# A change to a kernel

A Trainium2 kernel in raw Bass. Each change is traced through the code before it is run; then its result is given, and at the end why.

## The inputs

From the reference program:

~~~python
D_MODEL = 1024
BATCH = 1
SEQ = 512
DEPTH = 2
MEM_LEN = 256
HEAD_DIM = 64
N_SB_HEADS = 12
N_MEM_HEADS = 4
DIL_GROUPS = ((128, 1), (512, 4), (2048, 16))
HEADS_PER_GROUP = 4
N_DIL_HEADS = HEADS_PER_GROUP * len(DIL_GROUPS)
SB_WIDTH = N_SB_HEADS * HEAD_DIM
MEM_WIDTH = N_MEM_HEADS * HEAD_DIM
DIL_WIDTH = N_DIL_HEADS * HEAD_DIM
D_FF = 2816
CONV_WIDTH = 3
Q_BLOCK = 128
N_A_LAYERS = DEPTH // 2
N_B_LAYERS = DEPTH - N_A_LAYERS
EPS = 1e-6
ALIBI_MAX_BIAS = 8.0
kernel_name = "yoco_stickbreaking_dilated_hybrid"
_drawn_inputs = setup_inputs
def setup_inputs(seed: int = 0) -> dict:
    key = jax.random.key(seed)
    ks = jax.random.split(key, 24)
    def w(k, shape, fan_in):
        return jax.random.normal(k, shape, jnp.float32) * fan_in ** -0.5
    def gain(k, shape):
        return 1.0 + 0.02 * jax.random.normal(k, shape, jnp.float32)
    na, nb = N_A_LAYERS, N_B_LAYERS
    return {
        'x': jax.random.normal(ks[0], (BATCH, SEQ, D_MODEL), jnp.float32),
        'mem': jax.random.normal(ks[1], (BATCH, MEM_LEN, D_MODEL), jnp.float32),
        'a_norm_attn': gain(ks[2], (na, D_MODEL)),
        'a_w_in': w(ks[3], (na, D_MODEL, 3 * SB_WIDTH + MEM_WIDTH), D_MODEL),
        'a_w_out': w(ks[4], (na, SB_WIDTH + MEM_WIDTH, D_MODEL), SB_WIDTH + MEM_WIDTH),
        'a_norm_mem': gain(ks[5], (na, D_MODEL)),
        'a_w_mem_kv': w(ks[6], (na, D_MODEL, 2 * MEM_WIDTH), D_MODEL),
        'a_norm_ffn': gain(ks[7], (na, D_MODEL)),
        'a_ffn_up': w(ks[8], (na, D_MODEL, 2 * D_FF), D_MODEL),
        'a_ffn_conv': w(ks[9], (na, CONV_WIDTH, 2 * D_FF), CONV_WIDTH),
        'a_ffn_down': w(ks[10], (na, D_FF, D_MODEL), D_FF),
        'kv_norm': gain(ks[11], (D_MODEL,)),
        'w_kv_shared': w(ks[12], (D_MODEL, 2 * DIL_WIDTH), D_MODEL),
        'b_norm_attn': gain(ks[13], (nb, D_MODEL)),
        'b_w_in': w(ks[14], (nb, D_MODEL, DIL_WIDTH + MEM_WIDTH), D_MODEL),
        'b_w_out': w(ks[15], (nb, DIL_WIDTH + MEM_WIDTH, D_MODEL), DIL_WIDTH + MEM_WIDTH),
        'b_norm_mem': gain(ks[16], (nb, D_MODEL)),
        'b_w_mem_kv': w(ks[17], (nb, D_MODEL, 2 * MEM_WIDTH), D_MODEL),
        'b_norm_ffn': gain(ks[18], (nb, D_MODEL)),
        'b_ffn_up': w(ks[19], (nb, D_MODEL, 2 * D_FF), D_MODEL),
        'b_ffn_conv': w(ks[20], (nb, CONV_WIDTH, 2 * D_FF), CONV_WIDTH),
        'b_ffn_down': w(ks[21], (nb, D_FF, D_MODEL), D_FF),
        'final_norm': gain(ks[22], (D_MODEL,)),
    }
def setup_inputs(seed=0):
    import zlib
    import numpy as np
    out = dict(_drawn_inputs(seed))
    spreads = {}
    factors = {'a_norm_attn': 3.927,
     'a_norm_mem': 8.0,
     'a_norm_ffn': 3.849,
     'kv_norm': 8.0,
     'b_norm_attn': 8.0,
     'b_norm_mem': 8.0,
     'b_norm_ffn': 4.824,
     'final_norm': 2.828}
    for name, (base, spread) in spreads.items():
        noise = np.random.default_rng([zlib.crc32(name.encode()), seed]).standard_normal(out[name].shape)
        drawn = base * np.exp(spread * noise) if base else spread * noise
        out[name] = __import__('jax').numpy.asarray(drawn.astype(out[name].dtype))
    for name, factor in factors.items():
        out[name] = (out[name] * factor).astype(out[name].dtype)
    return out
~~~

## The kernel

This version passes the check below. Parts that the changes do not touch are left out, as marked.

~~~python
from contextlib import ExitStack
import numpy as np
import concourse.bass as bass
from concourse import mybir
F32 = mybir.dt.float32
F32R = mybir.dt.float32r
ALU = mybir.AluOpType
ACT = mybir.ActivationFunctionType
AX_X = mybir.AxisListType.X
P = 128
T = 512
D = 1024
KT = D // P
TT = T // P
M = 256
DH = 64
PAIRS = 6
MH = 4
# ... lines 19 to 23 left out
BIG = 1e30
RAW = 3
# ... lines 26 to 30 left out
N_ATA = 10
# ... lines 32 to 34 left out
N_QMB = 102
N_ATB = 104
N_OUTB = 122
N_UPB = 130
# ... lines 39 to 47 stand in the diff
    c = np.zeros((P, C_ALL), np.float32)
    p = np.arange(P)[:, None]
    q = np.arange(P)[None, :]
# ... lines 51 to 57 stand in the diff
    c[:, C_D0:C_D0 + 2 * P] = np.where((delta >= 0) & (delta <= P), -delta, -BIG)
    c[:, C_D1:C_D1 + P] = np.where(p >= q, -4.0 * (p - q), -BIG)
    c[:, C_D2:C_D2 + P] = np.where((p >= q) & ((p - q) % 4 == 0), -4.0 * (p - q), -BIG)
    for r in range(4):
        c[:, C_E + r * P:C_E + (r + 1) * P] = q == 4 * (p % 32) + r
# ... lines 63 to 65 left out
def build(nc, x, mem, a_norm_attn, a_w_in, a_w_out, a_norm_mem, a_w_mem_kv, a_norm_ffn, a_ffn_up, a_ffn_conv,
          a_ffn_down, kv_norm, w_kv_shared, b_norm_attn, b_w_in, b_w_out, b_norm_mem, b_w_mem_kv, b_norm_ffn,
          b_ffn_up, b_ffn_conv, b_ffn_down, final_norm, cst, out):
    ctx = ExitStack()
    with ctx:
        def sb(name, shape, dt=F32):
            return ctx.enter_context(nc.sbuf_tensor(name, shape, dt))
# ... lines 73 to 79 stand in the diff
        raw = sb("raw", [P, RAW, D])
        w_hi = sb("w_hi", [P, SPLIT, D], F32R)
        w_lo = sb("w_lo", [P, SPLIT, D], F32R)
        bm = sb("bm", [P, 2560], F32R)
        ar = sb("ar", [P, 22528], F32R)
        af = sb("af", [P, 4096])
        gains = sb("gains", [P, 56])
        conv = sb("conv", [P, 6 * 44])
        rT = sb("rT", [P, T])
# ... lines 89 to 113 stand in the diff
        qmB = ar[:, 0:2048].rearrange("p (s f t) -> p s f t", s=2, f=2)
        pmTB = ar[:, 4096:6144].rearrange("p (s k t) -> p s k t", s=2, k=2)
        qkB = [t.rearrange("p (x s t) -> p x s t", x=2, s=2) for t in
               (ar[:, 8192:10240], ar[:, 0:2048], ar[:, 8192:10240], bm[:, 0:2048], ar[:, 8192:10240], bm[:, 0:2048])]
        pT = [(ar[:, 10240:10752], ar[:, 10752:11264]), (oT_hi[:, 5, :], oT_lo[:, 5, :])]
        vB = ar[:, 19456:22528].rearrange("p (g s k f) -> p g s k f", g=3, s=2, k=TT)
        act_hi = ar[:, 0:11264].rearrange("p (k t) -> p k t", k=FT)
        act_lo = ar[:, 11264:22528].rearrange("p (k t) -> p k t", k=FT)
        wx_hi = ar[:, 0:4096].rearrange("p (i d) -> p i d", i=DX)
# ... lines 123 to 135 left out
        ze = af[:, 1024:2048].rearrange("p (b t) -> p b t", b=2)
        spf = af[:, 2048:3072].rearrange("p (b t) -> p b t", b=2)
        wf = af[:, 3072:4096].rearrange("p (b t) -> p b t", b=2)
# ... lines 139 to 164 left out
        ld_id, ld_cst, ld_g, ld_cw = (sem(n) for n in ("ld_id", "ld_cst", "ld_g", "ld_cw"))
        ld_mem = [sem(f"ld_mem_rows{t}") for t in range(2)]
        gain_tr, m_newton, m_norm_act, x_copied = (sem(n) for n in ("gain_tr", "m_newton", "m_norm_act", "x_copied"))
        ld_x = [sem(f"ld_x_cols{hf}") for hf in range(2)]
        raw_full = [sem(f"raw_full{i}") for i in range(RAW)]
        hi_done, lo_done = sem("hi_done"), sem("lo_done")
        tile_done = sem("tile_done")
        evicted = sem("evicted")
        cr_ready, tab_tr, tab_ready = sem("cr_ready"), sem("tab_tr"), sem("tab_ready")
        m_sq, m_var, m_exp, m_norm, m_tr, ym_hi, ym_lo = (sem(n) for n in ("m_sq", "m_var", "m_exp", "m_norm", "m_tr", "ym_hi", "ym_lo"))
        x_tr, h_ready, yhi, ylo, sq_done, ss_add = (sem(n) for n in ("x_tr", "h_ready", "yhi", "ylo", "sq_done", "ss_add"))
        ss_done, r_guess, r_ready = sem("ss_done"), sem("r_guess"), sem("r_ready")
        act_self, dve_self = sem("act_self"), sem("dve_self")
# ... lines 178 to 184 stand in the diff
            "z_done", "ln_done", "sp_max", "sp_acc", "sp_hi", "sp_lo", "cum_done", "w_exp", "wt_hi", "wt_lo", "av_done",
            "o_hi", "o_ev"))
        f_done = sem("f_done")
        tap_done, conv_half, conv_done, silu_done, prod_done, act_hi_done, act_lo_done, down_done = (sem(n) for n in (
            "tap_done", "conv_half", "conv_done", "silu_done", "prod_done", "act_hi_done", "act_lo_done", "down_done"))
        sc_done, bmax, bexp, co_gather, co_diff, co_exp, co_spread, co_back, scaled, bt_done, pt_hi, pt_lo, bav = (
            sem(n) for n in ("sc_done", "bmax", "bexp", "co_gather", "co_diff", "co_exp", "co_spread", "co_back",
                             "scaled", "bt_done", "pt_hi", "pt_lo", "bav"))
        o_mm, o_sum = sem("o_mm"), sem("o_sum")
        oa_mm, oa_sum = sem("oa_mm"), sem("oa_sum")
        ld_gf, h_tr, h_moved = sem("ld_gf"), sem("h_tr"), sem("h_moved")
        fin_mm, fin_x, fin_var, fin_sq, fin_guess, fin_out, stored = (sem(n) for n in (
            "fin_mm", "fin_x", "fin_var", "fin_sq", "fin_guess", "fin_out", "stored"))
        selfcount = {"act": 0, "dve": 0}
        def tokens(ap, residues):
            return ap.rearrange("p (i r) -> p r i", r=4) if residues else by_tile(ap)
        def by_tile(ap):
# ... lines 202 to 221 stand in the diff
            return ap.rearrange("p k (h d) -> p k h d", h=2)
        def sp_at(a, hp):
            return (1536 + 512 * hp, 768 + 384 * hp, 384 * hp + P, 384 * hp)[a]
        SEQ_A = [("F", 0, 3), ("C", 0), ("F", 3, 7), ("N", 0), ("F", 7, 11), ("B", 0), ("F", 11, 12), ("C", 1),
                 ("F", 12, 15), ("N", 1), ("F", 15, 18), ("D", 0), ("F", 18, 19), ("B", 1), ("C", 2), ("F", 19, 23),
# ... lines 227 to 234 stand in the diff
            if g == 0:
                base = hp * 7 * P
                return [(base, P)] + [(base + P + 2 * P * (i - 1), 2 * P) for i in (1, 2, 3)]
            base = 14 * P + (g - 1) * 8 * P + hp * 4 * P
            return [(base + P * i, P) for i in range(4)]
        BATCHES = []
        for hp in range(2):
# ... lines 242 to 250 left out
        SEQ_B = [("P", 0, 0, 0, 3), ("C", 4), ("P", 0, 0, 3, 5), ("N", 4), ("P", 0, 0, 5, 8), ("P", 0, 1, 0, 5),
# ... lines 252 to 273 left out
                 ("O", 6, 4), ("O", 6, 6), ("O", 7, 0), ("A", 1, 6), ("T", 1, 7), ("O", 7, 2), ("O", 7, 4),
# ... lines 275 to 278 left out
                 ("O", 14, 3), ("O", 14, 5), ("O", 15, 7), ("O", 15, 1), ("O", 15, 3), ("O", 15, 5)]
        def nb(jj, s):
            return N_ATB + B_TILES.index((jj, s))
        def pt_buffer(jp, b):
# ... lines 283 to 295 stand in the diff
        def half_queries(hf):
            return slice(hf * T // 2, (hf + 1) * T // 2)
        POOL_LOW = (1, 2)
# ... lines 299 to 303 left out
        h_blk = af[:, 0:4096].rearrange("p (c t k q) -> p c t k q", c=4, t=TT, k=KT)
# ... lines 305 to 356 left out
        def _(sp):
# ... lines 358 to 360 left out
            def load(n, m, src):
                if m >= RAW:
                    sp.wait_ge(lo_done, n - (RAW - 1))
                dst = raw[:, m % RAW, :]
                if len(src.shape) == 3:
                    dst = dst.rearrange("p (k f) -> p k f", k=src.shape[1])
# ... lines 367 to 394 left out
            for n in range(N_UPA):
# ... lines 396 to 399 left out
                if n == N_QMA + 3:
                    sp.wait_ge(x_tr, KT)
                    sp.dma_start(cst_nat, cst[:, 0:C_R]).then_inc(ld_cst, 16)
                    sp.dma_start(cs[:, 2 * P:C_ALL - CS_FROM], cst[:, CS_FROM + 2 * P:C_ALL]).then_inc(ld_cst, 16)
# ... lines 404 to 412 left out
            sp.wait_ge(stored, 16 * 2 * TT)
        @block.gpsimd
        def _(pool):
            def squares(e):
                for k in range(KT):
# ... lines 418 to 421 left out
                    if k == 0:
                        if e == 0:
                            pool.wait_ge(tab_tr, 1)
                        else:
                            pool.wait_ge(ss_done, e)
                        ins = nc.gpsimd.tensor_copy(ss[:], sq[:, 0, :])
# ... lines 428 to 434 stand in the diff
                pool.wait_ge(hi_done, n + 1)
                pool.wait_ge(lo_done, n)
                nc.gpsimd.tensor_tensor(w_lo[:, n % SPLIT, :], raw[:, n % RAW, :], w_hi[:, n % SPLIT, :].bitcast(F32),
# ... lines 438 to 472 stand in the diff
        @block.scalar
        def _(act):
            def link(ins):
                selfcount["act"] += 1
                ins.then_inc(act_self, 1)
                act.wait_ge(act_self, selfcount["act"])
            def ring(n, m=None, turn=0):
# ... lines 480 to 483 left out
                nc.scalar.activation(w_hi[:, m % SPLIT, :], raw[:, m % RAW, :], ACT.Copy).then_inc(hi_done, 1)
            def absorb(e, k):
# ... lines 486 to 488 left out
                nc.scalar.activation(y_hi[:, k, :], hT[:, k, :], ACT.Copy, scale=gain(g, k)).then_inc(yhi, 1)
                if c >= 2:
                    act.wait_ge(ss_add, c - 1)
                nc.scalar.activation(sq[:, k % 2, :], hT[:, k, :], ACT.Square).then_inc(sq_done, 1)
            def high_x(k):
                act.wait_ge(x_tr, k + 1)
                nc.scalar.activation(y_hi[:, k, :], banks[4 + k % 2][:], ACT.Copy, scale=gain(G_A, k)).then_inc(yhi, 1)
                if k % 2:
                    nc.scalar.activation(hT[:, k, :], banks[4 + k % 2][:], ACT.Copy).then_inc(x_copied, 1)
            def square_x(k):
# ... lines 499 to 504 left out
                nc.scalar.activation(sq[:, k % 2, :], hT[:, k, :], ACT.Square).then_inc(sq_done, 1)
            def rms(e):
                act.wait_ge(ss_done, e + 1)
                link(nc.scalar.activation(newt, TR[:], ACT.Ln, scale=-1.0 / D, bias=st[:, 200:201]))
                nc.scalar.activation(rT[:], newt, ACT.Exp, scale=-0.5).then_inc(r_guess, 1)
            def v_high(iv, dst, src):
                act.wait_ge(vt_tr, iv + 1)
                nc.scalar.activation(dst, src, ACT.Copy).then_inc(v_hi, 1)
            def qk_high(i, dst, l=0):
                act.wait_ge(kq_f, i + 1)
                nc.scalar.activation(dst, qkfs[l], ACT.Copy).then_inc(kq_hi, 1)
# ... lines 516 to 524 left out
            nc.scalar.activation(st[:, 6:8], st[:, 2:4], ACT.Exp, scale=-0.5).then_inc(m_exp, 1)
            act.wait_ge(gain_tr, 1)
            link(nc.scalar.activation(gains[:], TAB[:, 0:56], ACT.Copy))
            def mem_high(i):
# ... lines 529 to 533 left out
                nc.scalar.activation(ym[:, l, 0, k, :], MT[k], ACT.Copy, scale=gain((G_MA, G_MB)[l], k)).then_inc(ym_hi, 1)
            ring(0)
            act.wait_ge(m_newton, 1)
            nc.scalar.activation(m_nat[:, 1, :], m_nat[:, 1, :], ACT.Copy, scale=st[:, 7:8]).then_inc(m_norm_act, 1)
# ... lines 538 to 546 left out
            for n in range(8):
# ... lines 548 to 551 left out
                if f < 2:
                    nc.scalar.activation(km[l][:, 0, f, :], banks[n % 2][:, 0:M], ACT.Copy).then_inc(km_hi, 1)
# ... lines 554 to 561 left out
                if n == 2:
                    act.wait_ge(tab_tr, 1)
                    nc.scalar.activation(conv[:], TR[:, 0:264], ACT.Copy).then_inc(tab_ready, 1)
# ... lines 565 to 572 left out
            def mem_pt_high(i):
# ... lines 574 to 576 left out
                for kt in range(2):
                    nc.scalar.activation(pmTs[i // MH][:, 0, kt, :], banks[4 + kt][:], ACT.Copy).then_inc(mpt_hi, 1)
            def mem_o_high(i):
                f, hf = divmod(i % MH, 2)
                act.wait_ge(mav, i + 1)
# ... lines 582 to 588 stand in the diff
                    j, s = divmod(n - N_ATA, 3)
# ... lines 590 to 596 stand in the diff
            rms(0)
            qk_high(0, qm[:, 0, 0, :])
# ... lines 599 to 605 stand in the diff
                     "F": lambda *span: fill_events(span)}[op](*a)
            def out_event_a(q, k):
                u, x = divmod(q, KT)
                if k == OUT_KS_A[u][-1]:
                    if x % 2:
# ... lines 611 to 643 stand in the diff
                def tile(c, n, m, turn, f):
                    if not (isinstance(n, int) and n == n_up):
                        ring(n + 2, m + 2, turn)
                    act.wait_ge(evicted, n + 1 - 22 * l)
                    nc.scalar.activation(cb[:, m % 2, :], ub[:, m % 2, :], ACT.Copy, scale=f).then_inc(tap_done, 1)
                def pair(q, n, m, turn, fa, fg):
# ... lines 650 to 656 left out
                    nc.scalar.activation(act_hi[:, q - FT * l, :] if isinstance(q, int) else
                                         act_hi[:, bass.ds(q - FT * l, 1), :], prod, ACT.Copy).then_inc(act_hi_done, 1)
# ... lines 659 to 674 left out
                for i in range(DX):
# ... lines 676 to 678 left out
                    nc.scalar.activation(wx_hi[:, i, :], raw[:, n % RAW, :], ACT.Copy).then_inc(hi_done, 1)
                if l == 0:
                    for n in (N_QMB, N_QMB + 1):
                        act.wait_ge(raw_full[n % RAW], 16 * (n // RAW + 1))
                        act.wait_ge(tile_done, n_dn + DK + n % SPLIT - 1)
                        nc.scalar.activation(w_hi[:, n % SPLIT, :], raw[:, n % RAW, :], ACT.Copy).then_inc(hi_done, 1)
# ... lines 685 to 759 left out
        def _(dve):
            def link(ins):
                selfcount["dve"] += 1
                ins.then_inc(dve_self, 1)
                dve.wait_ge(dve_self, selfcount["dve"])
# ... lines 765 to 887 left out
            def pair_v_low(j):
                v_low(4 + j, vv_heads(j, 1), vv_heads(j, 0), by_head(pair_v_bank(j)))
                dve.wait_ge(v_lo, 4 + j + 1)
                nc.vector.engine_nop().then_inc(evicted, 1)
            def fill_events(fill):
                for n in finished(fill):
                    j, s = divmod(n - N_ATA, 3)
                    if s < 2:
                        qk_float(2 + 2 * j + s, n, (QSCALE, 1.0)[s])
                    else:
                        dve.wait_ge(tile_done, n + 1)
                        dve.wait_ge(vt_tr, 4 + j)
                        nc.vector.tensor_tensor(vTs[0], banks[n % 2][:], rT[:], ALU.mult).then_inc(vt_ready, 1)
                    ring(n + 2)
                    if s < 2:
                        qk_low(2 + 2 * j + s, qk[:, j % 2, s, 1, :], qk[:, j % 2, s, 0, :])
# ... lines 904 to 914 left out
            def out_event_a(q, k):
                u, x = divmod(q, KT)
                n = N_OUTA + q // 2
                if k != OUT_KS_A[u][-1]:
                    return
                if x % 2:
                    dve.wait_ge(tile_done, n + 1)
                else:
                    dve.wait_ge(oa_mm, q // 2 + 1)
                if u:
                    dve.wait_ge(oa_sum, q)
                nc.vector.tensor_tensor(hT[:, x, :], hT[:, x, :], banks[x % 2][:], ALU.add).then_inc(oa_sum, 1)
                dve.wait_ge(oa_sum, q + 1)
                if u:
                    nc.vector.engine_nop().then_inc(h_ready, 1)
                if x % 2:
                    nc.vector.engine_nop().then_inc(evicted, 1)
                if u and x:
                    absorb_low(1, x - 1)
                if x % 2:
# ... lines 935 to 972 stand in the diff
                    if m >= N_UPA + 2:
                        dve.wait_ge(tap_done, c - 1)
                    u, o = ub[:, m % 2, :], cb[:, m % 2, :]
                    nc.vector.tensor_tensor(u, banks[m % 2][:], rT[:], ALU.mult).then_inc(evicted, 1)
# ... lines 977 to 979 left out
                    nc.vector.scalar_tensor_tensor(out=o[:, 1:T], in0=u[:, 0:T - 1], scalar=taps[1], in1=o[:, 1:T],
                                                   op0=ALU.mult, op1=ALU.add).then_inc(conv_half, 1)
                    dve.wait_ge(conv_half, c + 1)
                    nc.vector.scalar_tensor_tensor(out=o[:, 2:T], in0=u[:, 0:T - 2], scalar=taps[0], in1=o[:, 2:T],
                                                   op0=ALU.mult, op1=ALU.add).then_inc(conv_done, 1)
                def pair(q, n, m, col):
# ... lines 986 to 989 left out
                    nc.vector.tensor_tensor(prod, cb[:, 0, :], sg, ALU.mult).then_inc(prod_done, 1)
                    dve.wait_ge(act_hi_done, q + 1)
                    k = slice(q - FT * l, q - FT * l + 1) if isinstance(q, int) else bass.ds(q - FT * l, 1)
                    nc.vector.tensor_tensor(act_lo[:, k, :], prod, act_hi[:, k, :].bitcast(F32),
                                            ALU.subtract).then_inc(act_lo_done, 1)
# ... lines 995 to 1002 left out
                for j in range(2, 6):
                    ring(n_dn + j)
                    if l == 1:
                        dve.wait_ge(act_lo_done, 2 * FT)
                        for k in (2 * j - 4, 2 * j - 3):
                            nc.vector.transpose(h_blk[:, :, :, k, :].rearrange("p c t q -> p t c q"),
                                                hT[:, k, :].rearrange("p (t c q) -> p t c q", t=TT, c=4)).then_inc(h_tr, 1)
# ... lines 1010 to 1012 left out
                for i in range(DX):
# ... lines 1014 to 1016 left out
                    nc.vector.tensor_tensor(wx_lo[:, i, :], raw[:, n % RAW, :], wx_hi[:, i, :].bitcast(F32),
                                            ALU.subtract).then_inc(lo_done, 1)
                if l == 0:
                    ring(N_QMB)
                    ring(N_QMB + 1)
                    added = 0
                    for what, k in Y_B:
                        while added < min(k + 2, KT) and what == "y":
                            if added < KT - 1:
                                dve.wait_ge(f_done, added + 1)
# ... lines 1027 to 1063 left out
            def scores(jj):
                jp, g = divmod(jj, 3)
                for hp in range(2):
# ... lines 1067 to 1079 left out
                    dst = own0[:, 0, hp, :] if g == 0 else nmax[:, g, hp, :]
                    nc.vector.tensor_scalar(dst, smax, -1.0, None, ALU.mult).then_inc(bmax, 1)
                    dve.wait_ge(bmax, 2 * jj + hp + 1)
            def coefficients(jp):
# ... lines 1084 to 1089 left out
                for g in range(3):
                    ins = nc.vector.tensor_tensor(coef[:, g], nmin, nmax[:, g], ALU.subtract)
# ... lines 1092 to 1107 left out
            def scale_weights(jp, b):
                g, hp, blocks, _ = BATCHES[b]
# ... lines 1110 to 1182 left out
        def _(pe):
            mm = nc.tensor.matmul
            def steps(n, m, ks, y, y_ready=None, width=T):
                bank = banks[m % 2][:, 0:width]
# ... lines 1187 to 1225 left out
            def v_transpose(iv, count):
                pe.wait_ge(vt_ready_of(iv)[0], vt_ready_of(iv)[1])
                src = m_vT if count == 2 else vTs[iv >= 10]
                dst = banks[(N_ATA + 3 * (iv - 4) + 2) % 2] if 4 <= iv < 10 else TR
# ... lines 1230 to 1316 left out
            def fill(span):
                if not span:
                    return
                s = span[0]
                while s < span[1]:
                    n, k = N_ATA + s // 8, s % 8
                    e = min(span[1], s - k + 8)
                    if k == 0:
                        pe.wait_ge(lo_done, n + 1)
                        pe.wait_ge(evicted, n - 1)
                    steps(n, n, range(k, k + e - s), y)
                    s = e
            def out_step_a(q, k):
                u, x = divmod(q, KT)
                e, h = divmod(q, 2)
                n = N_OUTA + e
                ks = OUT_KS_A[u]
                if k == ks[0]:
                    pe.wait_ge(lo_done, n + 1)
                    if q < 2:
                        pe.wait_ge(evicted, ev_count(N_OUTA - 2 + q))
                    else:
                        pe.wait_ge(oa_sum, q - 1)
                if k < PAIRS:
                    pe.wait_ge(o_ev, k + 1)
                else:
                    pe.wait_ge(mo_ev, MH)
                c = P * (k % 4 * 2 + h)
                w = [t[:, n % SPLIT, c:c + P] for t in (w_hi, w_lo)]
                mm(banks[h][:], w[0], oT_hi[:, k, :], start=(k == ks[0]), stop=False)
                mm(banks[h][:], w[0], oT_lo[:, k, :], start=False, stop=False)
                last = mm(banks[h][:], w[1], oT_hi[:, k, :], start=False, stop=(k == ks[-1]))
                if k == ks[-1]:
                    last.then_inc(tile_done if h else oa_mm, 1)
            def out_step_b(q, k):
# ... lines 1352 to 1361 left out
                if k < PAIRS:
                    pe.wait_ge(o_ev, PAIRS + 2 * B_ORDER.index(k) + 2)
                else:
                    pe.wait_ge(mo_ev, 2 * MH)
                c = P * (k // 2 * 2 + h)
                w = [t[:, n % SPLIT, c:c + P] for t in (w_hi, w_lo)]
                mm(banks[h][:], w[0], oT_hi[:, k, :], start=(k == ks[0]), stop=False)
                mm(banks[h][:], w[0], oT_lo[:, k, :], start=False, stop=False)
                last = mm(banks[h][:], w[1], oT_hi[:, k, :], start=False, stop=(k == ks[-1]))
                if k == ks[-1]:
                    last.then_inc(tile_done if h else o_mm, 1)
            for op, *a in SEQ_A:
                if op != "N":
# ... lines 1375 to 1445 stand in the diff
                tile(n_up, n_up, l, y, lambda k: pe.wait_ge(ylo, y_wait(e, k)))
                sum_squares(e)
                tile(n_up + 1, n_up + 1, l, y)
# ... lines 1449 to 1451 left out
                def down(k, n, m, first):
# ... lines 1453 to 1456 left out
                    for f in order:
# ... lines 1458 to 1460 left out
                        for s, (a, b) in enumerate(((w[0], act_hi), (w[0], act_lo), (w[1], act_hi))):
                            last = mm(banks[f][:], a, b[:, kk, :], start=(first and s == 0), stop=(s == 2),
                                      skip_group_check=True)
# ... lines 1464 to 1562 left out
            def batch_transposes(jp, b):
                blocks = BATCHES[b][2]
# ... lines 1565 to 1571 left out
            def batch_values(jp, b):
                g, hp, blocks, _ = BATCHES[b]
# ... lines 1574 to 1608 left out
~~~

## The check

Each version is built for the chip and then run in the instruction-level simulator with its race detector on. The run must end, and the outputs must be finite and agree with the reference within bounds. A version can fail by a data race, a semaphore race, a deadlock, NaN or inf, wrong values, a read of memory that it has not written, or a refusal by the build. The simulator fills memory that was never written with NaN and refuses most reads of bytes that still belong to an earlier tile.

## Change 1, to the kernel above

~~~diff
--- before.py
+++ after.py
@@ -39,9 +39,9 @@
 N_DNB = 174
 N_ALL = 196
 B_ORDER = [0, 2, 4, 1, 3, 5]
-C_NST, C_NTRI, C_MASK, C_ID, C_NONE, C_D0, C_D1, C_D2, C_E = 0, 128, 256, 384, 512, 640, 896, 1024, 1152
-C_ALL = 1664
-C_R = 5 * P
+C_NST, C_NTRI, C_MASK, C_ID, C_NONE, C_D0, C_D1, C_D2, C_E = 0, 128, 256, 512, 640, 768, 1024, 1152, 1280
+C_ALL = 1792
+C_R = 6 * P
 CS_FROM = C_ID
 G_A, G_MA, G_FA, G_KV, G_B, G_MB, G_FB = range(7)
 def constants():
@@ -51,7 +51,8 @@
     c[:, C_ID:C_ID + P] = p == q
     c[:, C_NST:C_NST + P] = -1.0 * (p < q)
     c[:, C_NTRI:C_NTRI + P] = -1.0 * (p >= q)
-    c[:, C_MASK:C_MASK + P] = -BIG * (p >= q)
+    for i in range(2):
+        c[:, C_MASK + P * i:C_MASK + P * (i + 1)] = -BIG * (p >= q)
     c[:, C_NONE:C_NONE + P] = -1.0
     w = np.arange(2 * P)[None, :]
     delta = p + P - w
@@ -73,7 +74,6 @@
         def sem(name):
             return ctx.enter_context(nc.semaphore(name))
         cs = sb("cs", [P, C_ALL - CS_FROM])
-        cr = sb("cr", [P, C_R], F32R)
         hT = sb("hT", [P, KT, T])
         y_hi = sb("y_hi", [P, KT, T], F32R)
         y_lo = sb("y_lo", [P, KT, T], F32R)
@@ -89,25 +89,30 @@
         ss = sb("ss", [P, T])
         sq = sb("sq", [P, 2, T])
         st = sb("st", [P, 208])
-        banks = [ctx.enter_context(nc.psum_tensor(f"bank{i}", [P, T], F32)) for i in range(8)]
+        b0, b1 = (ctx.enter_context(nc.psum_tensor(f"bank{i}", [P, T], F32)) for i in (0, 1))
+        ZP = [ctx.enter_context(nc.psum_tensor(f"score_banks{i}", [P, 2, T], F32)) for i in (2, 4)]
+        b6, b7 = (ctx.enter_context(nc.psum_tensor(f"bank{i}", [P, T], F32)) for i in (6, 7))
+        banks = [b0, b1] + [z[:, i, :] for z in ZP for i in range(2)] + [b6, b7]
         mem_s = [banks[2], banks[3]]
         TR = banks[7]
         OB = banks[6]
-        ZB = (banks[2], banks[3], banks[4], banks[5], banks[7])
-        vv_gap = ar[:, 12288:15360].rearrange("p (n x d) -> p n x d", n=4 * TT, x=3)[:, :, 1, :]
+        OBS = (banks[6], banks[7])
+        cr = ar[:, 14336:14336 + C_R]
         cst_nat = af[:, 1024:1024 + C_R]
         ident = cs[:, C_ID - CS_FROM:C_ID - CS_FROM + P]
         nones = cs[:, C_NONE - CS_FROM:C_NONE - CS_FROM + P]
-        nst_r, ntri_r, mask_r, ident_r, nones_r = (cr[:, c:c + P] for c in (C_NST, C_NTRI, C_MASK, C_ID, C_NONE))
+        nst_r, ntri_r, ident_r, nones_r = (cr[:, c:c + P] for c in (C_NST, C_NTRI, C_ID, C_NONE))
+        mask2_r = cr[:, C_MASK:C_MASK + 2 * P]
         def gain(norm, k):
             return gains[:, norm * 8 + k:norm * 8 + k + 1]
         oT_hi = ar[:, 0:4096].rearrange("p (k t) -> p k t", k=KT)
         oT_lo = ar[:, 4096:8192].rearrange("p (k t) -> p k t", k=KT)
         ym = ar[:, 0:8192].rearrange("p (l s k t) -> p l s k t", l=2, s=2, k=KT)
         qk = ar[:, 8192:12288].rearrange("p (b x s t) -> p b x s t", b=2, x=2, s=2)
-        vv = ar[:, 12288:15360].rearrange("p (b s k f) -> p b s k f", b=2, s=2, k=TT)
+        vv = ar[:, 12288:14336].rearrange("p (b k h s d) -> p b k h s d", b=2, k=TT, h=2, s=2)
         spb = ar[:, 15360:20480].rearrange("p (s n) -> p s n", s=2)
-        ww = ar[:, 20480:22528].rearrange("p (b s t) -> p b s t", b=2, s=2)
+        ww = ar[:, 20480:22528].rearrange("p (h s t) -> p h s t", h=2, s=2)
+        osum = ss
         qm = ar[:, 15360:17408].rearrange("p (s f t) -> p s f t", s=2, f=2)
         am = ar[:, 17408:19968]
         pmT = ar[:, 19968:22016].rearrange("p (s k t) -> p s k t", s=2, k=2)
@@ -178,7 +183,8 @@
         kq_f, kq_hi, kq_lo = sem("kq_f"), sem("kq_hi"), sem("kq_lo")
         km_hi = sem("km_hi")
         vt_ready, vt_tr, v_hi, v_lo = sem("vt_ready"), sem("vt_tr"), sem("v_hi"), sem("v_lo")
-        vv_zero, vm_zero = sem("vv_zero"), sem("vm_zero")
+        vm_zero = sem("vm_zero")
+        o_half, o_add = sem("o_half"), sem("o_add")
         ms_done, mmx, mexp, mpn, mt_done, mpt_hi, mpt_lo, mav, mo_hi, mo_ev = (sem(n) for n in (
             "ms_done", "mmx", "mexp", "mpn", "mt_done", "mpt_hi", "mpt_lo", "mav", "mo_hi", "mo_ev"))
         z_done, ln_done, sp_max, sp_acc, sp_hi, sp_lo, cum_done, w_exp, wt_hi, wt_lo, av_done, o_hi, o_ev = (sem(n) for n in (
@@ -202,20 +208,24 @@
             return ap.rearrange("p (r i) -> p r i", r=4)
         def ev_count(n):
             return n + 1 if n < N_DNA else n + 1 - 22
-        UP = 6
-        U = UP * PAIRS
+        NP = 3 * PAIRS
         UNIT = [(3, 2), (1,), (0,)]
-        def unit(u):
-            j, i = divmod(u, UP)
-            blocks = UNIT[i // 2]
-            return j, i % 2, blocks, sum(T - P * a for a in blocks)
-        def sp_f32(u):
-            hp, blocks, n = unit(u)[1:]
-            return (sq if blocks[0] == 3 else spf)[:, hp, 0:n]
+        def unit(p):
+            j, i = divmod(p, 3)
+            return j, i, UNIT[i], sum(T - P * a for a in UNIT[i])
+        def softplus_f32(p):
+            i, _, n = unit(p)[1:]
+            return (spf if i else sq)[:, :, 0:n]
+        def softplus_split(p, s):
+            blocks, n = unit(p)[2:]
+            o = sp_at(blocks[0], 0)
+            return spb[:, s, o:o + 2 * n].rearrange("p (h n) -> p h n", h=2)
+        def scores_of(p):
+            return ZP[p % 2][:, :, 0:unit(p)[3]]
         def in_unit(a):
             return P if a == 2 else 0
         def vv_heads(j, s):
-            return vv[:, j % 2, s].rearrange("p k (x d) -> p k x d", x=3)[:, :, 0::2, :]
+            return vv[:, j % 2, :, :, s, :]
         def vm_heads(l, s, f):
             return vm[l][:, s, :, f].rearrange("p k (x d) -> p k x d", x=3)[:, :, 0::2, :]
         def by_head(ap):
@@ -227,8 +237,10 @@
                  ("N", 2), ("F", 23, 25), ("D", 1), ("F", 25, 26), ("B", 2), ("C", 3), ("N", 3), ("F", 26, 31),
                  ("V", 0), ("F", 31, 32), ("D", 2), ("B", 3), ("F", 32, 37), ("D", 3)]
         DONE = max(t[2] for t in SEQ_A if t[0] == "F")
-        LEFT, SPREAD = 24 * PAIRS - DONE, UP * (PAIRS - 1)
-        ATT_FILL = [(DONE + LEFT * t // SPREAD, DONE + LEFT * (t + 1) // SPREAD) if t < SPREAD else None for t in range(U + 5)]
+        HALVES = 2 * (NP + 2)
+        LEFT, SPREAD = 24 * PAIRS - DONE, 6 * (PAIRS - 1)
+        ATT_FILL = [(DONE + LEFT * h // SPREAD, DONE + LEFT * (h + 1) // SPREAD) if h < SPREAD else None
+                    for h in range(HALVES)]
         def finished(fill, n0=N_ATA):
             return [n0 + s // 8 for s in range(*fill) if s % 8 == 7] if fill else []
         def score_blocks(g, hp):
@@ -283,13 +295,13 @@
             return 1 if b % 2 and not (jp and b == len(BATCHES) - 1) else 0
         OUT_KS_A = [[0, 1, 2, 3], [6, 7, 4, 5]]
         ahead = [(q, k) for q in range(KT) for k in OUT_KS_A[0]]
-        OUT_PER_SLOT = (2, 2, 4, 4, 3, 3, 3, 3, 3, 3, 2)
-        OUT_SLOT = {UP * (PAIRS - 1) + i: ahead[sum(OUT_PER_SLOT[:i]):sum(OUT_PER_SLOT[:i + 1])]
-                    for i in range(len(OUT_PER_SLOT))}
+        OUT_PER_HALF = (4, 4, 4, 4, 3, 3, 4, 3, 3, 0)
+        OUT_HALF = {6 * (PAIRS - 1) + i: ahead[sum(OUT_PER_HALF[:i]):sum(OUT_PER_HALF[:i + 1])]
+                    for i in range(len(OUT_PER_HALF))}
         OUT_REST = [(q, k) for q in (KT, KT + 1) for k in (6, 7, 4)] + [(KT, 5), (KT + 1, 5)] + \
             [(q, k) for q in range(KT + 2, 2 * KT) for k in OUT_KS_A[1]]
-        def v_due(fills, t):
-            before = fills[t - 1] if t else None
+        def v_due(h):
+            before = ATT_FILL[h - 1] if h else None
             return [(n - N_ATA) // 3 for n in finished(before) if (n - N_ATA) % 3 == 2]
         def pair_v_bank(j):
             return banks[(N_ATA + 3 * j + 2) % 2][:].rearrange("p (k f) -> p k f", k=TT)
@@ -428,7 +440,6 @@
                     else:
                         ins = nc.gpsimd.tensor_tensor(ss[:], ss[:], sq[:, k % 2, :], ALU.add)
                     ins.then_inc(ss_add, 1)
-            nc.gpsimd.memset(vv_gap.bitcast(F32), 0.0).then_inc(vv_zero, 1)
             for gap in vm_gaps:
                 nc.gpsimd.memset(gap.bitcast(F32), 0.0).then_inc(vm_zero, 1)
             for n in POOL_LOW:
@@ -438,35 +449,40 @@
                                         ALU.subtract).then_inc(lo_done, 1)
             squares(0)
             added = 0
-            for t in range(U + 4):
-                if t >= 4:
-                    u = t - 4
-                    n = unit(u)[3]
-                    pool.wait_ge(w_exp, u + 1)
-                    if u >= 2:
-                        pool.wait_ge(av_done, u - 1)
-                    nc.gpsimd.tensor_scalar(ww[:, u % 2, 0, 0:n], wf[:, u % 2, 0:n], 1.0, 0.0,
-                                            ALU.mult, ALU.add).then_inc(wt_hi, 1)
-                if 1 <= t <= U:
-                    u = t - 1
-                    hp, blocks, n = unit(u)[1:]
-                    o = sp_at(blocks[0], hp)
-                    pool.wait_ge(sp_max, u + 1)
-                    if u >= UP:
-                        pool.wait_ge(cum_done, u - 3)
-                    if u == 0:
+            for t in range(NP + 2):
+                if t < NP:
+                    i = unit(t)[1]
+                    pool.wait_ge(sp_max, t + 1)
+                    if t >= 3:
+                        pool.wait_ge(cum_done, t - 1)
+                    if t == 0:
                         pool.wait_ge(mav, MH)
-                    f = sp_f32(u)
-                    if blocks[0] == 3:
+                    f = softplus_f32(t)
+                    if i == 0:
                         added += 1
-                        nc.gpsimd.tensor_tensor(f[:, 2 * P:3 * P], f[:, 2 * P:3 * P], f[:, 0:P], ALU.add).then_inc(sp_acc, 1)
-                        pool.wait_ge(sp_acc, added)
-                    elif blocks[0] == 1:
-                        added += 1
-                        nc.gpsimd.tensor_tensor(f[:, P:3 * P], f[:, P:3 * P], sp_f32(u - 2)[:, P:3 * P],
+                        nc.gpsimd.tensor_tensor(f[:, :, 2 * P:3 * P], f[:, :, 2 * P:3 * P], f[:, :, 0:P],
                                                 ALU.add).then_inc(sp_acc, 1)
                         pool.wait_ge(sp_acc, added)
-                    nc.gpsimd.tensor_scalar(spb[:, 0, o:o + n], f, 1.0, 0.0, ALU.mult, ALU.add).then_inc(sp_hi, 1)
+                    elif i == 1:
+                        added += 1
+                        nc.gpsimd.tensor_tensor(f[:, :, P:3 * P], f[:, :, P:3 * P], softplus_f32(t - 1)[:, :, P:3 * P],
+                                                ALU.add).then_inc(sp_acc, 1)
+                        pool.wait_ge(sp_acc, added)
+                    nc.gpsimd.tensor_scalar(softplus_split(t, 0), f, 1.0, 0.0, ALU.mult, ALU.add).then_inc(sp_hi, 1)
+                if 1 <= t <= NP:
+                    p = t - 1
+                    n = unit(p)[3]
+                    pool.wait_ge(w_exp, p + 1)
+                    if p:
+                        pool.wait_ge(av_done, p)
+                    nc.gpsimd.tensor_scalar(ww[:, :, 0, 0:n], wf[:, :, 0:n], 1.0, 0.0, ALU.mult, ALU.add).then_inc(wt_hi, 1)
+                if t >= 4 and (t - 4) % 3 == 0:
+                    j = (t - 4) // 3
+                    pool.wait_ge(o_add, 2 * (j + 1))
+                    if j == 0:
+                        pool.wait_ge(mo_ev, MH)
+                    nc.gpsimd.tensor_scalar(oT_hi[:, j, :], osum[:], 1.0, 0.0, ALU.mult, ALU.add).then_inc(o_hi, 1)
+            pool.wait_ge(o_ev, PAIRS)
             squares(1)
             squares(2)
             squares(3)
@@ -582,7 +598,7 @@
                 nc.scalar.activation(oT_hi[:, 6 + f, half_queries(hf)], OB[:, half_queries(hf)], ACT.Copy).then_inc(mo_hi, 1)
             def pair_v_high(j):
                 if j >= 2:
-                    act.wait_ge(av_done, UP * (j - 1))
+                    act.wait_ge(av_done, 3 * (j - 1))
                 v_high(4 + j, vv_heads(j, 0), by_head(pair_v_bank(j)))
             def fill_events(fill):
                 for n in finished(fill):
@@ -590,7 +606,7 @@
                     ring(n + 2)
                     if s < 2:
                         if j >= 2:
-                            act.wait_ge(z_done, UP * (j - 1))
+                            act.wait_ge(z_done, 3 * (j - 1))
                         qk_high(2 + 2 * j + s, qk[:, j % 2, s, 0, :])
             mem_v_high(3)
             ring(N_QMA + 2)
@@ -599,7 +615,7 @@
             ring(N_QMA + 3)
             qk_high(1, qm[:, 0, 1, :])
             act.wait_ge(ld_cst, 32)
-            nc.scalar.activation(cr[:], cst_nat, ACT.Copy).then_inc(cr_ready, 1)
+            nc.scalar.activation(cr, cst_nat, ACT.Copy).then_inc(cr_ready, 1)
             for op, *a in SEQ_A:
                 if op != "N":
                     {"C": mem_exp, "B": mem_pt_high, "D": mem_o_high, "V": pair_v_high,
@@ -611,33 +627,37 @@
                         ring(N_OUTA + q // 2 + 2)
                     if u:
                         absorb(1, x)
-            for t in range(U + 5):
-                if 4 <= t < U + 4:
-                    u = t - 4
-                    n = unit(u)[3]
-                    act.wait_ge(cum_done, u + 1)
-                    if u >= 2:
-                        act.wait_ge(wt_lo, u - 1)
-                    nc.scalar.activation(wf[:, u % 2, 0:n], ZB[u % 5][:, 0:n], ACT.Exp).then_inc(w_exp, 1)
-                if 1 <= t <= U:
-                    u = t - 1
-                    n = unit(u)[3]
-                    act.wait_ge(z_done, u + 1)
-                    if u >= 2:
-                        act.wait_ge(sp_max, u - 1)
-                    e = ze[:, u % 2, 0:n]
-                    link(nc.scalar.activation(e, ZB[u % 5][:, 0:n], ACT.Abs))
+            def half_events(h):
+                fill_events(ATT_FILL[h])
+                for j in v_due(h):
+                    pair_v_high(j)
+                for q, k in OUT_HALF.get(h, ()):
+                    out_event_a(q, k)
+            for t in range(NP + 2):
+                if t < NP:
+                    n = unit(t)[3]
+                    act.wait_ge(z_done, t + 1)
+                    if t:
+                        act.wait_ge(sp_max, t)
+                    e = ze[:, :, 0:n]
+                    link(nc.scalar.activation(e, scores_of(t), ACT.Abs))
                     link(nc.scalar.activation(e, e, ACT.Exp, scale=-1.0))
                     nc.scalar.activation(e, e, ACT.Ln, bias=1.0).then_inc(ln_done, 1)
-                fill_events(ATT_FILL[t])
-                for j in v_due(ATT_FILL, t):
-                    pair_v_high(j)
-                for q, k in OUT_SLOT.get(t, ()):
-                    out_event_a(q, k)
-                if t >= 5 and (t - 5) % UP == UP - 1:
-                    j = (t - 5) // UP
-                    act.wait_ge(av_done, t - 4)
-                    nc.scalar.activation(oT_hi[:, j, :], OB[:], ACT.Copy).then_inc(o_hi, 1)
+                half_events(2 * t)
+                if 1 <= t <= NP:
+                    p = t - 1
+                    act.wait_ge(cum_done, p + 1)
+                    if p:
+                        act.wait_ge(wt_lo, p)
+                    nc.scalar.activation(wf[:, :, 0:unit(p)[3]], scores_of(p), ACT.Exp).then_inc(w_exp, 1)
+                if t >= 4 and (t - 4) % 3 == 0:
+                    j = (t - 4) // 3
+                    act.wait_ge(av_done, 3 * (j + 1))
+                    if j:
+                        act.wait_ge(o_ev, j)
+                    for hp in range(2):
+                        nc.scalar.activation(osum[DH * hp:DH * (hp + 1), :], OBS[hp][DH:P, :], ACT.Copy).then_inc(o_half, 1)
+                half_events(2 * t + 1)
             for q, k in OUT_REST:
                 out_event_a(q, k)
             def ffn(l, n_up, n_dn):
@@ -935,38 +955,44 @@
                     ring(n + 2)
                 if u and x == KT - 1:
                     absorb_low(1, x)
-            for t in range(U + 5):
-                if 2 <= t < U + 2:
-                    u = t - 2
-                    hp, blocks, n = unit(u)[1:]
-                    dve.wait_ge(sp_hi, u + 1)
-                    o = sp_at(blocks[0], hp)
-                    nc.vector.tensor_tensor(spb[:, 1, o:o + n], sp_f32(u), spb[:, 0, o:o + n].bitcast(F32),
+            def half_events(h):
+                fill_events(ATT_FILL[h])
+                for j in v_due(h):
+                    pair_v_low(j)
+                for q, k in OUT_HALF.get(h, ()):
+                    out_event_a(q, k)
+            def pair_out_low(j):
+                dve.wait_ge(o_hi, j + 1)
+                nc.vector.tensor_tensor(oT_lo[:, j, :], osum[:], oT_hi[:, j, :].bitcast(F32), ALU.subtract).then_inc(o_ev, 1)
+            for t in range(NP + 2):
+                if t < NP:
+                    n = unit(t)[3]
+                    dve.wait_ge(ln_done, t + 1)
+                    if t:
+                        dve.wait_ge(sp_lo, t)
+                    nc.vector.scalar_tensor_tensor(out=softplus_f32(t), in0=scores_of(t), scalar=0.0, in1=ze[:, :, 0:n],
+                                                   op0=ALU.max, op1=ALU.add).then_inc(sp_max, 1)
+                half_events(2 * t)
+                if t < NP:
+                    dve.wait_ge(sp_hi, t + 1)
+                    nc.vector.tensor_tensor(softplus_split(t, 1), softplus_f32(t), softplus_split(t, 0).bitcast(F32),
                                             ALU.subtract).then_inc(sp_lo, 1)
-                if 4 <= t < U + 4:
-                    u = t - 4
-                    n = unit(u)[3]
-                    dve.wait_ge(wt_hi, u + 1)
-                    nc.vector.tensor_tensor(ww[:, u % 2, 1, 0:n], wf[:, u % 2, 0:n], ww[:, u % 2, 0, 0:n].bitcast(F32),
+                if t >= 5 and (t - 5) % 3 == 0:
+                    pair_out_low((t - 5) // 3)
+                if 1 <= t <= NP:
+                    p = t - 1
+                    n = unit(p)[3]
+                    dve.wait_ge(wt_hi, p + 1)
+                    nc.vector.tensor_tensor(ww[:, :, 1, 0:n], wf[:, :, 0:n], ww[:, :, 0, 0:n].bitcast(F32),
                                             ALU.subtract).then_inc(wt_lo, 1)
-                if 1 <= t <= U:
-                    u = t - 1
-                    n = unit(u)[3]
-                    dve.wait_ge(ln_done, u + 1)
-                    if u >= 2:
-                        dve.wait_ge(sp_lo, u - 1)
-                    nc.vector.scalar_tensor_tensor(out=sp_f32(u), in0=ZB[u % 5][:, 0:n], scalar=0.0,
-                                                   in1=ze[:, u % 2, 0:n], op0=ALU.max, op1=ALU.add).then_inc(sp_max, 1)
-                fill_events(ATT_FILL[t])
-                for j in v_due(ATT_FILL, t):
-                    pair_v_low(j)
-                for q, k in OUT_SLOT.get(t, ()):
-                    out_event_a(q, k)
-                if t >= 5 and (t - 5) % UP == UP - 1:
-                    j = (t - 5) // UP
-                    dve.wait_ge(o_hi, j + 1)
-                    nc.vector.tensor_tensor(oT_lo[:, j, :], OB[:], oT_hi[:, j, :].bitcast(F32),
-                                            ALU.subtract).then_inc(o_ev, 1)
+                if t >= 4 and (t - 4) % 3 == 0:
+                    j = (t - 4) // 3
+                    for hp in range(2):
+                        dve.wait_ge(o_half, 2 * j + hp + 1)
+                        a = slice(DH * hp, DH * (hp + 1))
+                        nc.vector.tensor_tensor(osum[a, :], OBS[hp][0:DH, :], osum[a, :], ALU.add).then_inc(o_add, 1)
+                half_events(2 * t + 1)
+            pair_out_low(PAIRS - 1)
             def ffn(l, n_up, n_dn):
                 def tile(c, n, m, taps):
                     dve.wait_ge(tile_done, n + 1)
@@ -1375,71 +1401,75 @@
                     {"C": mem_scores, "B": mem_transposes, "D": mem_values, "V": lambda j: v_transpose(4 + j, TT),
                      "F": lambda *span: fill(span)}[op](*a)
             def z_scores(t):
-                j, _, blocks, n = unit(t)
-                if t >= 4:
-                    pe.wait_ge(w_exp, t - 3)
-                    pe.wait_ge(r_ready, 1)
-                    pe.wait_ge(v_lo, MH)
+                j, i, blocks, n = unit(t)
+                if t >= 2:
+                    pe.wait_ge(w_exp, t - 1)
                 else:
                     pe.wait_ge(mexp, 4 * MH)
                     pe.wait_ge(mpt_lo, 2 * MH)
-                if t % UP == 0:
+                if i == 0:
                     pe.wait_ge(kq_lo, 2 + 2 * j + 2)
                 for a in blocks:
                     for s, (b, c) in enumerate(((0, 0), (0, 1), (1, 0))):
                         for hp in range(2):
                             r = DH * hp
-                            o = ZB[(t + hp) % 5][:, in_unit(a):in_unit(a) + T - P * a]
+                            o = ZP[t % 2][:, hp, in_unit(a):in_unit(a) + T - P * a]
                             mm(o, qk[r:r + DH, j % 2, 1, b, P * a:P * (a + 1)], qk[r:r + DH, j % 2, 0, c, P * a:T],
                                start=(s == 0 and a == blocks[0]), stop=False, skip_group_check=True)
-                for u in (t, t + 1):
-                    for a in blocks:
-                        last = mm(ZB[u % 5][:, in_unit(a):in_unit(a) + P], ident_r, mask_r, start=False, stop=True,
-                                  skip_group_check=True)
-                    last.then_inc(z_done, 1)
-            def values(u):
-                j, hp, blocks, n = unit(u)
-                pe.wait_ge(wt_lo, u + 1)
-                if blocks[0] == 3:
+                w = P * len(blocks)
+                for hp in range(2):
+                    last = mm(ZP[t % 2][:, hp, 0:w], ident_r, mask2_r[:, 0:w], start=False, stop=True, skip_group_check=True)
+                last.then_inc(z_done, 1)
+            def values(t):
+                j, i, blocks, n = unit(t)
+                pe.wait_ge(wt_lo, t + 1)
+                if i == 0:
                     pe.wait_ge(v_lo, 4 + j + 1)
                     if j:
-                        pe.wait_ge(o_ev, j)
-                if u == 0:
+                        pe.wait_ge(o_add, 2 * j)
+                if t == 0:
                     pe.wait_ge(mo_ev, MH)
-                    pe.wait_ge(vv_zero, 1)
-                for a in blocks:
-                    for s, (b, c) in enumerate(((0, 0), (0, 1), (1, 0))):
-                        o = in_unit(a)
-                        last = mm(OB[:, P * a:T], vv[:, j % 2, b, a, DH * hp:DH * hp + P],
-                                  ww[:, u % 2, c, o:o + T - P * a], start=(hp == 0 and a == 3 and s == 0),
-                                  stop=(hp == 1 and a == 0 and s == 2), skip_group_check=True)
+                    pe.wait_ge(r_ready, 1)
+                for hp in range(2):
+                    for a in blocks:
+                        w = slice(in_unit(a), in_unit(a) + T - P * a)
+                        mm(OBS[hp][:, P * a:T], vv[:, j % 2, a, hp].rearrange("p s d -> p (s d)"), ww[:, hp, 0, w],
+                           start=(a == 3), stop=False, skip_group_check=True)
+                        last = mm(OBS[hp][0:DH, P * a:T], vv[:, j % 2, a, hp, 0, :], ww[:, hp, 1, w],
+                                  start=False, stop=(a == 0), skip_group_check=True)
                 last.then_inc(av_done, 1)
-            def later_sums(u):
-                hp, blocks, n = unit(u)[1:]
-                dst = ZB[u % 5]
-                pe.wait_ge(sp_lo, u + 1)
+            def later_sums(t):
+                blocks, n = unit(t)[2:]
+                pe.wait_ge(sp_lo, t + 1)
                 later = {3: 3, 1: 2, 0: 1}[blocks[0]]
                 nb = T - P * later
-                o = sp_at(later, hp)
                 m = nones_r if blocks[0] == 0 else nst_r
-                for s in range(2):
-                    mm(dst[:, n - nb:n], m, spb[:, s, o:o + nb], start=False, stop=False, skip_group_check=True)
-                o = sp_at(blocks[0], hp)
-                for s in range(2):
-                    last = mm(dst[:, 0:n], ntri_r, spb[:, s, o:o + n], start=False, stop=(s == 1), skip_group_check=True)
+                for hp in range(2):
+                    dst = ZP[t % 2][:, hp, :]
+                    o = sp_at(later, hp)
+                    for s in range(2):
+                        mm(dst[:, n - nb:n], m, spb[:, s, o:o + nb], start=False, stop=False, skip_group_check=True)
+                    o = sp_at(blocks[0], hp)
+                    for s in range(2):
+                        last = mm(dst[:, 0:n], ntri_r, spb[:, s, o:o + n], start=False, stop=(s == 1), skip_group_check=True)
                 last.then_inc(cum_done, 1)
-            for t in range(U + 5):
-                fill(ATT_FILL[t])
-                for j in v_due(ATT_FILL, t):
+            def half_steps(h):
+                fill(ATT_FILL[h])
+                for j in v_due(h):
                     v_transpose(4 + j, TT)
-                for n, k in OUT_SLOT.get(t, ()):
-                    out_step_a(n, k)
-                if 5 <= t < U + 5:
-                    values(t - 5)
-                if t < U and t % 2 == 0:
+                for q, k in OUT_HALF.get(h, ()):
+                    out_step_a(q, k)
+            for t in range(NP + 2):
+                if t < NP:
                     z_scores(t)
-                if 3 <= t < U + 3:
-                    later_sums(t - 3)
+                half_steps(2 * t)
+                if 1 <= t <= NP:
+                    later_sums(t - 1)
+                if t >= 2:
+                    values(t - 2)
+                half_steps(2 * t + 1)
+            for q, k in OUT_REST:
+                out_step_a(q, k)
             def ffn(l, n_up, n_dn):
                 e = 2 * l + 1
                 pe.wait_ge(o_sum if l else oa_sum, 2 * KT - 1)
~~~

### Trace

1. Hunks in order.
 - Constants: the mask grows to 256 columns, C_ID becomes 512, C_ALL 1792, C_R 768; the mask is written twice.
 - The tensor `cr` goes away. PSUM becomes b0, b1, two 2-bank `ZP`, b6, b7. `cr` now aliases ar[14336:15104], `vv` shrinks to 12288:14336, `ww` is single-buffered by head, `osum = ss`.
 - Semaphores: `vv_zero` out, `o_half` and `o_add` in.
 - Units become head pairs: NP = 18, with new helpers, 40 half-slots, and OUT_PER_HALF.
 - Pool: no `vv_gap` memset; split, weight and `o_hi` work are re-paired.
 - ACT, DVE and PE: loops rewritten; the counts for `av_done`, `z_done` and others change.

2. Constants and space. `cs` is 1792-512 = 1280 columns, as before (1664-384). `ident` sits at cs 0 and `nones` at cs 128. The DMA of the remainder, `cst[:, CS_FROM + 2 * P:C_ALL]`, is symbolic and still starts at C_D0 = 768. SBUF shrinks by 2560 B per partition. PSUM is 2+4+4+2+2 banks' worth of KiB pairs? Corrected: 2+2+4+4+2+2 = 16 KiB, exactly 8 banks, with each ZP starting on a bank boundary (4 KiB, 8 KiB).

3. Is ar[14336:15104] free when `cr` is written? The old pool memset of `vv_gap` covered slices across 12288:15360 as its first instruction without waits, so those slices had no earlier user; the lines for other early aliases are left out. New `vv` ends at 12288 + 2·4·2·2·64 = 14336, and `spb` starts at 15360. Later `act_lo` (11264:22528) overwrites `cr`, but only behind up-projection tiles that PE issues after its last `later_sums`. Whether layer B reads a `_r` constant lies in omitted lines. `cst_nat` grows to af 1024:1792, loaded after `x_tr` KT; other early af users there are not printed.

4. Scores. Trip 0: blocks (3,2), n = 384, banks 2 and 3, after `mexp` 16 and `mpt_lo` 8. For each hp the first matmul has start and clears its own bank; block 2 goes to columns 128:384 and overwrites. The two row tiles (r = 0, 64) write different banks. The mask matmul is 256 wide, covering the diagonals at 0:128 and 128:256, which matches `in_unit`. For i = 1 and 2, w = 128. Trip 2 reuses banks 2,3 after `pe.wait_ge(w_exp, t - 1)` = 1, the final reader of unit 0. That closes reuse.

5. Two-bank reads. ACT Abs and the DVE `scalar_tensor_tensor` read [P,2,n]; the Trainium skill states that one instruction may read multiple PSUM banks. DVE takes only one PSUM input, with `ze` in SBUF. ACT exp(t-1) and DVE max(t) use opposite ZP halves, so no bank is shared.

6. Softplus buffers. `softplus_split` offsets: (3) 0:768, (1) 768:1536, (0) 1536:2560, with head stride n equal to the steps in `sp_at`. Writing slot i at t must follow `later_sums` of t-3 and, for i = 0 and 1, of t-2 (which reads the slot as `later`). `pool.wait_ge(cum_done, t - 1)` covers units 0..t-2. At t = 0 `mav` MH protects `qm`, `am` and `pmT`. `spf` serves i = 1 and then i = 2: DVE waits `sp_lo` t, which follows pool's `sp_hi`. `sq` is rewritten only at t+3. The sums are as before: (p>=q)(sp2+sp3) plus (p<q)sp3.

7. Weights. `wf` single: ACT waits `wt_lo` p. `ww` single: pool waits `av_done` p before unit p, and DVE follows `wt_hi`. At p = 0 the old `pmT` bytes are covered by the earlier `mav` wait.

8. Values. lhsT is 128 columns, hi|lo. Rows 0:64 get vhi·whi and rows 64:128 get vlo·whi; the second matmul adds vhi·wlo to rows 0:64. Only a = 3 has start, clearing the whole bank; its second matmul finds bits set and adds. For a = 2, columns 256:384 are overwritten and 384:512 added. Rows 64:128 never see a stop; the score columns past the mask are likewise read without one, and the skill calls `last_mm` without effect.

9. Bank 7 is also TR. Can `values(0)` overwrite TR too early? `r_ready` 1 follows ACT's Ln of TR, and `v_lo` 5 covers the four memory transposes. The waits removed from `z_scores` reappear here. The later `sum_squares(1)` depends on pool's squares, which stand behind `o_ev` 6.

10. Output. ACT copies OBS[hp][64:128] to `osum`, DVE adds OBS[hp][0:64] in place. For hp = 1 in0 starts at partition 0 in PSUM and in1 at 64 in SBUF; the quadrant rule concerns two SBUF inputs, so it does not apply. `o_half` 2j+hp+1 orders the pair, and ACT on bank 7 beside DVE on bank 6 does not collide. Pool reads after `o_add` 2(j+1), DVE subtracts after `o_hi`, ACT rewrites after `o_ev` j. PE restarts the bank after `o_add` 2j. `ss` itself: squares(0) was consumed before `rms(0)` passed `ss_done`, and squares(1) starts after `o_ev` PAIRS.

11. Could the loops deadlock? At t, PE needs `w_exp` t-1 (ACT t-1), `sp_lo` t (DVE t-1), `wt_lo` t-1 (DVE t-1). ACT exp needs `cum_done` t from the same PE trip. Pool `wt_hi(t-1)` needs `av_done` t-1, that is values(t-2), same PE trip. At t = 4: `av_done` 3 from values(2), then o_half, o_add, o_hi, and DVE consumes at t = 5 after `sp_lo(5)`, which pool reaches after that `o_hi`. Last: t = 19 gives values(17), j = 5, then `pair_out_low(5)` after the loop. No cycle.

12. Fill. 107 steps over 30 halves from 37. `z_scores(3j)` needs 24j+16 steps; available 37+21.4j: j=1 58 against 40, j=5 144 against 136. Writing `qk` of j=2 ends its first tile at h = 5 (t = 2), and `z_done` 3 comes from trip 2's start. For j=5, h = 25, `z_done` 12 holds. v: due at h = 4, 10, 17, 24, 30; j=2 at t=5 needs `av_done` 3 from t=4, j=5 at t=15 needs 12 from t=13; all precede values(3j). A half adds at most 4 steps, so a v bank is not wanted again (8 steps) before its transpose.

13. Output steps. OUT_PER_HALF sums to 32. h = 30 needs `o_ev` 4, given at t = 14; q = 1 at h = 31 needs `evicted` 28, given after `pair_v_low(5)` in h = 30. OUT_REST k = 4, 5 need `o_ev` 5 and 6, delivered before DVE's remaining events.

14. Weighing. The riskiest access is PE's start into bank 7 shared with TR, closed by `pe.wait_ge(r_ready, 1)` and the `v_lo` wait; next, `osum` on `ss`, closed by `pool.wait_ge(o_ev, PAIRS)`. The remaining doubt is unseen users of the moved `cr` bytes and the larger `cst_nat`. The forecast is a pass.

Verdict before the run: it passes the check (chance of passing: 80 in 100).

### Result

The version failed with a data race.

~~~text
RaceCondition: Single-core race (core 0)
READ(w_hi) without proper synchronization with prior op WRITE(w_hi) which is Activation instruction #242, but this READ is only synchronized with Activation instructions through #238.
Prior Instruction I-1299 : ACT Activation wait:S[tile_done]>=35 out=[dt.float32r@w_hi_set:[[2048, 128], [1, 1024]]] in=[dt.float32@raw_set:[[3072, 128], [1, 1024]], 0, 1, 0] func=ActivationFunctionType.Copy  update:S[hi_done]++1
Current Instruction I-6196 :  PE Matmult wait:S[mo_ev]>=4 out=[dt.float32@bank0_set:[[512, 128], [1, 512]]] in=[dt.float32r@ar_set+3072:[[22528, 128], [1, 512]], dt.float32r@w_hi_set+512:[[2048, 128], [1, 128]]] start_tensor_calc=True stop_tensor_calc=False tile_size=(128, 128) tile_position=(0, 0) 
~~~

## Trying a fix

The message pairs ACT instruction #242, I-1299, a Copy into slot 0 of `w_hi` from slot 0 of `raw`, with PE's I-6196, a matmul into bank0. The copy waits for `tile_done` 35, so it writes tile 36, the first after `N_OUTA` + 7. The matmul starts a group, reads ar+3072, which is `oT_hi` k = 6, and reads `w_hi` at 512. It is therefore an `out_step_a` of the second half, q = 8 or 12, on tile 32 or 34. In a single pass all those reads precede the 35th `tile_done`; a read after it is a repeat. The change adds a PE loop over `OUT_REST` before `ffn`. The old kernel had none there, so its own loop likely stands in a left-out line and now runs second. A repair must leave one pass. Only the added loop is printed, and DVE gained none, so that one goes.

~~~diff
--- before.py
+++ after.py
@@ -1469,6 +1469,4 @@
                     values(t - 2)
                 half_steps(2 * t + 1)
-            for q, k in OUT_REST:
-                out_step_a(q, k)
             def ffn(l, n_up, n_dn):
                 e = 2 * l + 1
~~~

With the added loop gone, each remaining output step is issued once, before the `tile_done` increments that release `w_hi`, so tile 36 no longer meets an old reader. The risk is that no other loop exists, which would starve `oa_sum`; the old kernel passed without this one, so that is unlikely. A second fault may hide behind the first, in the moved `cr` bytes or in unseen users of `ss`. The order of the attention loops traces clean. Chance of passing: 83 in 100.

The patched version passed the check.

The pass bears out that the added PE loop was a second pass over `OUT_REST` and that PE still has one without it. The patch cures the fault, adds no wait and keeps the rest of the change, though the patched version was not run on a chip. Where the remaining loop stands was inferred, not read, because its lines are left out; that it exists follows from the pass, since the outputs need those steps. The moved `cr` and the new use of `ss` raised nothing in this run.

## Why change 1 failed

The rule, from the message, is that a read and a write of the same slot of `w_hi` must be ordered. Before the change one pass gave this order: the copy's `tile_done` wait counted the last output step that read the slot.

On a chip, by the code, the repeated steps can multiply the wrong weights, and q = 9, 11, 13 and 15 add four surplus `tile_done` increments that release later waits early.

The trace in hindsight. Step 1 summed PE up as "loops rewritten" and did not list the added `OUT_REST` loop. Step 13 then said "OUT_REST k = 4, 5 need `o_ev` 5 and 6, delivered before DVE's remaining events". It did not ask whether PE already ran the list elsewhere.

The printed diff gave the sign. `OUT_REST` and `out_step_a` already existed. ACT's `OUT_REST` loop is unchanged context, while PE's is a pure addition with no matching deletion. The old PE code needed those steps too, because `ffn` waits `oa_sum` for `2 * KT - 1`. DVE has no `OUT_REST` loop between its main loop and `def ffn` in either version, so a call placed later fits the kernel's own pattern. Counting `tile_done` per output tile over both passes would have given four too many.

Step 14 put the doubt on `cr` and `cst_nat`, which the patched version keeps. Step 11 found no cycle, but a deadlock search does not look for repeated work. The fill count of step 12 holds.

To carry over. When a rewrite adds a loop over an existing work list with no matching deletion, ask where the passing kernel already runs that list, and count the semaphore increments if it runs twice.
